# A change to a kernel

A Trainium2 kernel in raw Bass. Each change is traced through the code before it is run; then its result is given, and at the end why.

## The inputs

From the reference program:

~~~python
D_MODEL = 1024
BATCH = 1
SEQ = 512
DEPTH = 1
MIX_WIDTH = D_MODEL
DA_HEADS = 4
DA_QK_DIM = 64
DA_V_DIM = 2 * DA_QK_DIM
DA_WIDTH = DA_HEADS * DA_V_DIM
RET_HEADS = 4
RET_QK_DIM = 64
RET_V_DIM = 2 * RET_QK_DIM
RET_WIDTH = RET_HEADS * RET_V_DIM
Q_BLOCK = 128
RET_CHUNK = 128
EPS = 1e-6
DA_Q_COLS = DA_HEADS * 2 * DA_QK_DIM
DA_K_COLS = DA_HEADS * 2 * DA_QK_DIM
DA_V_COLS = DA_WIDTH
DA_G_COLS = DA_WIDTH
RET_Q_COLS = RET_HEADS * RET_QK_DIM
RET_K_COLS = RET_HEADS * RET_QK_DIM
RET_V_COLS = RET_WIDTH
RET_G_COLS = RET_WIDTH
IN_WIDTH = DA_Q_COLS + DA_K_COLS + DA_V_COLS + DA_G_COLS + RET_Q_COLS + RET_K_COLS + RET_V_COLS + RET_G_COLS
CONV_WIDTH = D_MODEL
CONV_K = 3
N_Q_HEADS = 16
N_KV_HEADS = 4
HEAD_DIM = 64
ATTN_WIDTH = N_Q_HEADS * HEAD_DIM
KV_WIDTH = N_KV_HEADS * HEAD_DIM
WINDOW = 128
BLOCK = 128
N_BRANCHES = 2
NEG_INF = -1e30
IN_COLS = sum(IN_SIZES)
SPLIT_POINTS = tuple(int(c) for c in np.cumsum(IN_SIZES)[:-1])
_drawn_inputs = setup_inputs
def setup_inputs(seed=0):
    out = dict(first_inputs(seed))
    for name, value in second_inputs(seed + 1).items():
        if name != "x":
            out[name + "_2"] = value
    return out
def setup_inputs(seed=0):
    import zlib
    import numpy as np
    out = dict(_drawn_inputs(seed))
    spreads = {}
    factors = {'norm_w': 3.102,
     'q_norm_w': 8.0,
     'k_norm_w': 8.0,
     'lambda_q1': 64.0,
     'lambda_q2': 3.71,
     'lambda_k2': 5.695,
     'subln_w': 8.0,
     'q_norm_g_2': 39.417,
     'k_norm_g_2': 33.595,
     'sinks_2': 64.0,
     'gate_b_2': 64.0,
     'norm_g_2': 3.589}
    for name, (base, spread) in spreads.items():
        noise = np.random.default_rng([zlib.crc32(name.encode()), seed]).standard_normal(out[name].shape)
        drawn = base * np.exp(spread * noise) if base else spread * noise
        out[name] = __import__('jax').numpy.asarray(drawn.astype(out[name].dtype))
    for name, factor in factors.items():
        out[name] = (out[name] * factor).astype(out[name].dtype)
    return out
~~~

## The kernel

This version passes the check below. Parts that the changes do not touch are left out, as marked.

~~~python
from contextlib import ExitStack
import concourse.bass as bass
from concourse import mybir
F32 = mybir.dt.float32
F32R = mybir.dt.float32r
I32 = mybir.dt.int32
ALU = mybir.AluOpType
ACT = mybir.ActivationFunctionType
AXX = mybir.AxisListType.X
P = 128
S = 512
ST = S // P
D = 1024
KC = D // P
EPS = 1e-6
LAMBDA_INIT = 0.8 - 0.6
HD = 64
QK_SCALE = HD ** -0.5
DA_HEADS = 4
RET_HEADS = 4
KV_HEADS = 4
GROUP = 4
TAB = (2 * ST - 1) * P
CENTRE = (ST - 1) * P
BIG = 1e30
R_GATE = 3 * KC
R_KW = R_GATE + 2 * KC
ROWS = R_KW + 5
SLOTS = 4
RSQRT_SEED = 0x5F3759DF
NAT, TRA = "natural", "transposed"
(U_K, U_Q, U_V, U_RQK, U_RV, U_GA, U_GR, U_O0, U_O1, U_KV, U_Q20, U_Q21, U_Z0, U_Z1) = range(14)
U_CONV = 14
U_GATE_A = U_CONV + KC
U_GATE_B = U_GATE_A + KC // 2
U_OUT = U_GATE_B + KC // 2
UNITS = U_OUT + 2
PIECES = 4 * UNITS
# ... lines 39 to 57 left out
UNIT = [unit_columns(u) for u in range(UNITS)]
NATURAL_BEFORE = [sum(UNIT[v][0] == NAT for v in range(u)) for u in range(UNITS)]
DA_STEPS = DA_HEADS * ST
WIN_STEPS = ST * KV_HEADS
DA_FIRST = 4 * U_RQK
RET_FIRST = DA_STEPS + 6
WIN_FIRST = 4 * U_Z0 + 5
XS_HOOKS = (9, 10, 11, 12, 13, 14, 20, 21)
TURNS = [("KT", U_Q, 0), ("QT", U_V, 0), ("KT2", U_Q20, 0), ("QT2", U_Q21, 0), ("QT2", U_Z0, 4)]
def steps_after(n, half):
# ... lines 68 to 77 left out
    for b, unit in enumerate((U_K, U_KV)):
# ... lines 79 to 86 left out
    if 2 <= i < 2 + 2 * KC and i % 2 == 0:
        out.append(("GATE", i // 2 - 1))
    for kind, unit, first in TURNS:
        j = 2 * (n - 4 * unit) + half - 3
        if 0 <= j < 4:
            out.append((kind, first + j))
    i = 2 * (n - 4 * U_KV) + half
    if i in XS_HOOKS:
        out.append(("XS", XS_HOOKS.index(i)))
    if (n, half) == (4 * U_V + 3, 0):
        out.append(("DECAYS", 0))
    g = 2 * (n - DA_FIRST) + half
    if 3 <= g < DA_STEPS + 3:
# ... lines 100 to 127 left out
    k, phase = divmod(2 * (n - WIN_FIRST) + half, 3)
# ... lines 129 to 141 left out
    if 0 <= i < 2 * KC and i % 2 == 0:
        out.append(("OS", i // 2))
    return out
STEPS = {(n, half): steps_after(n, half) for n in range(PIECES) for half in range(2)}
BANK_T_USERS = ("KT", "QT", "TW", "F", "KT2", "QT2", "TP")
T_USE = {}
for _n in range(PIECES):
    for _half in range(2):
        for _step in STEPS[(_n, _half)]:
            if _step[0] in BANK_T_USERS:
                T_USE[_step] = len(T_USE)
def tiles_done(n, half):
    u, q = divmod(n, 4)
    if UNIT[u][0] == TRA:
        return [(u, q)] if half == 1 else []
    return [(u, 2 * half), (u, 2 * half + 1)] if q == 3 else []
def build(nc, a):
    with ExitStack() as ctx:
        def sb(name, shape, dt=F32, stack=ctx):
            return stack.enter_context(nc.sbuf_tensor(name, shape, dt))
        def sem(name):
            return ctx.enter_context(nc.semaphore(name))
# ... lines 164 to 175 left out
        qws = sb("qws", [P, 1]); q2ws = sb("q2ws", [P, 1]); sub_s = sb("sub_s", [P, 1])
# ... lines 177 to 185 left out
        rs_x = sb("rs_x", [P, 2, ST])
        ssq = sb("ssq", [P, 4]); ssq_half = sb("ssq_half", [P, 4, 2])
        rs_v = sb("rs_v", [P, 32]); rs_y = sb("rs_y", [P, 32]); rs_t = sb("rs_t", [P, 32])
# ... lines 189 to 191 left out
        den2 = sb("den2", [P, 4, 4]); sink_e = sb("sink_e", [P, 4, 4]); rec2 = sb("rec2", [P, 4, 4])
        conv_w = cols[:, 0:R_GATE].rearrange("p (k t) -> p k t", k=3)
        gate_b = cols[:, R_GATE:R_KW]
        kw, qw, k2w, q2w, sub_w = (cols[:, r:r + 1] for r in range(R_KW, ROWS))
# ... lines 196 to 203 left out
        q_stack = sb("q_stack", [P, 2 * DA_HEADS, S], F32R, stack=scoring)
        scoring.close()
        q_decay = sb("q_decay", [P, ST, RET_HEADS, 2, HD], stack=one)
        q_decT = sb("q_decT", [P, RET_HEADS, S], stack=one)
        dup = ExitStack()
        heads_dup = sb("heads_dup", [P, ST, 16 * HD], stack=dup)
        dup.close()
        va = sb("va", [P, ST, 512], stack=one)
        rqk = sb("rqk", [P, ST, 512], stack=one)
# ... lines 213 to 217 left out
        sq = sb("sq", [P, S], stack=one)
# ... lines 219 to 225 left out
        k_hi2, k_lo2 = mix_hi, mix_lo
# ... lines 227 to 232 left out
        stage = prob[:].rearrange("p a b s -> p (a b) s")
# ... lines 234 to 246 left out
        k_dup = sb("k_dup", [P, ST, S], stack=turning)
# ... lines 248 to 253 left out
        prob2 = sb("prob2", [P, 2, GROUP, 256], stack=two)
        pT = sb("pT", [P, 2, GROUP, P], stack=two)
        sq2 = sb("sq2", [P, S], stack=two)
# ... lines 257 to 266 left out
        def q2(h):
            if h < 8:
                return q2_stack[:, h, :].rearrange("p (s q) -> p s q", s=ST)
            return (yc_hi if h < 12 else yc_lo)[:, 2:2 + ST, (h % 4) * P:(h % 4 + 1) * P]
        def halves(c):
            return (slice(0, HD), slice(HD, P))[::1 - 2 * c]
        stage2 = prob2[:].rearrange("p a b s -> p (a b s)").rearrange("p (t s) -> p t s", t=4)
        proj = ctx.enter_context(nc.psum_tensor("proj", [P, SLOTS, S], F32))
        score = ctx.enter_context(nc.psum_tensor("score", [P, 2, S], F32))
        bank_t = ctx.enter_context(nc.psum_tensor("bank_t", [P, S], F32))
        bank_o = ctx.enter_context(nc.psum_tensor("bank_o", [P, S], F32))
        def o2_heads(rows_, odd):
            return bank_o[rows_, :].rearrange("p (c odd q) -> p c odd q", c=2, odd=2)[:, :, odd, :]
# ... lines 280 to 304 left out
        heads_done = sem("heads_done")
        qk_hi_done = sem("qk_hi_done")
# ... lines 307 to 317 left out
        th_done = sem("th_done"); mixed = sem("mixed")
        scores2 = sem("scores2"); score2_read = sem("score2_read"); neg_max2 = sem("neg_max2")
        exp2_done = sem("exp2_done"); weight2_done = sem("weight2_done")
        v2_hi_done = sem("v2_hi_done"); pT_done = sem("pT_done"); pT_hi_done = sem("pT_hi_done"); pT_split = sem("pT_split")
        av2_done = sem("av2_done")
        o2_low = sem("o2_low")
        o2_summed = sem("o2_summed")
# ... lines 325 to 329 left out
        def wait_tile(eng, u, j):
            if UNIT[u][0] == NAT and j < 3:
                eng.wait_ge(natural_done, 3 * NATURAL_BEFORE[u] + j + 1)
            else:
                eng.wait_ge(piece_done, 4 * u + j + 1)
        def wait_evacuated(eng, u, j):
            eng.wait_ge(evacuated[j], u + 1)
        def bank(u, j):
            return proj[:, j, :]
        map_banks = [bank_t[:], bank_o[:]]
        xt_banks = [score[:, 0, :], score[:, 1, :], bank_o[:], bank_t[:]]
        N_PARAMS = 18
        block = ctx.enter_context(nc.Block())
        @block.sync
        def _(sp):
            def load_piece(n):
                u, q = divmod(n, 4)
                kind, cols = UNIT[u]
                if kind == NAT:
                    w, c = cols[0]
                    src = a[w][0, 256 * q:256 * q + 256, c:c + 512].rearrange("(k p) c -> p k c", p=P)
                    dst = w_raw[:, n % SLOTS, :].rearrange("p (k c) -> p k c", k=2)
                else:
                    w, c = cols[q]
                    src = a[w][0, :, c:c + P].rearrange("(k p) c -> p k c", p=P)
                    dst = w_raw[:, n % SLOTS, :].rearrange("p (k c) -> p k c", k=KC)
                sp.dma_start(dst, src).then_inc(raw_landed[n % SLOTS], 16)
            for s in range(ST):
                sp.dma_start(x_in[:, s, :], a["x"][0, s * P:(s + 1) * P, :]).then_inc(x_landed[s], 16)
                if s == 1:
                    load_piece(0)
            def load_parameters():
                sp.dma_start(rows[0:R_GATE, :], a["conv_w_2"][0].rearrange("k (t p) -> (k t) p", p=P)).then_inc(params, 16)
                sp.dma_start(rows[R_GATE:R_KW, :], a["gate_b_2"].rearrange("o (t p) -> (o t) p", p=P)).then_inc(params, 16)
                for i, w in enumerate(("k_norm_w", "q_norm_w", "k_norm_g_2", "q_norm_g_2")):
                    for h in range(2):
                        sp.dma_start(rows[R_KW + i:R_KW + i + 1, h * HD:(h + 1) * HD], a[w]).then_inc(params, 16)
                sp.dma_start(rows[ROWS - 1:ROWS, :], a["subln_w"]).then_inc(params, 16)
                for i, w in enumerate(("lambda_q1", "lambda_q2", "lambda_k1", "lambda_k2")):
                    sp.dma_start(lam_v[:, i, :], a[w][0, :].partition_broadcast(P)).then_inc(params, 16)
                for i, w in enumerate(("ret_decay_fwd", "ret_decay_bwd")):
                    sp.dma_start(dec[:, 4 * i:4 * i + 4], a[w][0, :].partition_broadcast(P)).then_inc(params, 16)
                sp.dma_start(sink[:], a["sinks_2"][0, :].partition_broadcast(P)).then_inc(params, 16)
            for n in range(1, PIECES):
                if n == SLOTS:
                    load_parameters()
                if n >= SLOTS:
                    sp.wait_ge(piece_done, n - SLOTS + 1)
                load_piece(n)
            for h in range(2):
                for s in range(ST):
                    wait_evacuated(sp, U_OUT + h, s)
                    sp.dma_start(a["out"][0, s * P:(s + 1) * P, h * 512:(h + 1) * 512],
                                 x1[:, s, h * 512:(h + 1) * 512]).then_inc(out_written, 16)
            sp.wait_ge(out_written, 16 * 2 * ST)
        @block.gpsimd
        def _(pool):
            pool.memset(ident[:], 0.0).then_inc(pool_chain, 1)
            pool.wait_ge(pool_chain, 1)
            pool.affine_select(out=ident[:], in_=ident[:], compare_op=ALU.not_equal, fill=1.0, base=0,
                               pattern=[[-1, P]], channel_multiplier=1).then_inc(setup, 1)
            pool.iota(table[:, 0, :].bitcast(I32), pattern=[[1, TAB]], base=-CENTRE, channel_multiplier=-1).then_inc(setup, 1)
            pool.memset(mask[:], 0.0).then_inc(pool_chain, 1)
            pool.wait_ge(pool_chain, 2)
            pool.affine_select(out=mask[:], in_=mask[:], compare_op=ALU.is_ge, fill=BIG, base=P,
                               pattern=[[-1, 2 * P]], channel_multiplier=1).then_inc(pool_chain, 1)
            pool.wait_ge(pool_chain, 3)
            pool.affine_select(out=mask[:], in_=mask[:], compare_op=ALU.is_ge, fill=BIG, base=-1,
                               pattern=[[1, 2 * P]], channel_multiplier=-1).then_inc(pool_chain, 1)
            pool.memset(own[:], 1.0).then_inc(pool_chain, 1)
            pool.wait_ge(pool_chain, 5)
            pool.affine_select(out=own[:], in_=own[:], compare_op=ALU.is_ge, fill=0.0, base=0,
                               pattern=[[1, P]], channel_multiplier=-1).then_inc(setup_mask, 1)
            def split(n, slot):
                pool.tensor_scalar(w_hi[:, slot, :], w_raw[:, slot, :], 1.0, 1.0, ALU.mult, ALU.mult).then_inc(hi_done, 1)
                pool.wait_ge(hi_done, n + 1)
                pool.tensor_tensor(w_lo[:, slot, :], w_raw[:, slot, :], w_hi[:, slot, :].bitcast(F32),
                                   ALU.subtract).then_inc(w_split, 1)
            for n in range(SLOTS):
                pool.wait_ge(raw_landed[n], 16)
                split(n, n)
            with pool.Fori(1, PIECES // SLOTS) as g:
                for slot in range(SLOTS):
                    pool.wait_ge(raw_landed[slot], 16 * g + 16)
                    pool.wait_ge(piece_done, SLOTS * g + slot - SLOTS + 1)
                    pool.sem_inc(slot_open, 1)
                    split(SLOTS * g + slot, slot)
        @block.scalar
        def _(act):
# ... lines 419 to 421 left out
            def done(ins):
                chain[0] += 1
                ins.then_inc(act_chain, 1)
                act.wait_ge(act_chain, chain[0])
            def take_xt(m):
                b, c = divmod(m, KC)
                act.wait_ge(xt_done, m + 1)
                if m == KC + 4:
                    act.wait_ge(ssq_done, 3 * ST)
                act.activation(x_raw[b][0][:, c, :], xt_banks[c % 4], ACT.Copy, scale=norm_cols[:, m:m + 1]).then_inc(xt_hi_done, 1)
            def row_squares(s):
                act.wait_ge(x_landed[s], 16)
                act.activation(sq_x[:, s, :], x_in[:, s, :], ACT.Square, accum_out=ssq[:, s:s + 1]).then_inc(ssq_done, 1)
# ... lines 435 to 442 left out
            def square(dst, src):
                if squares[0]:
                    act.wait_ge(sq_used, squares[0])
                act.activation(dst, src, ACT.Square).then_inc(sq_done, 1)
                squares[0] += 1
            def distance_table(h):
                act.activation(table[:, h % 2, :], diff[:], ACT.Abs, scale=2.0 ** (-8.0 * (h + 1) / DA_HEADS)).then_inc(distance_done, 1)
            last_tanh = ()
            def take_low(m):
                act.wait_ge(av2_done, m + 1)
                if m:
                    act.wait_ge(o2_gated, m)
                for odd in range(2):
                    act.activation(o2_sum[odd * HD:(odd + 1) * HD, :, :], o2_heads(slice(HD, P), odd), ACT.Copy).then_inc(o2_low, 1)
            def take_retention(m):
                act.wait_ge(rt_done, m + 1)
                if m == 6:
                    act.wait_ge(av_done, DA_STEPS)
                dst = rkT[:, m, :] if m < 2 else q_decT[:, m - 2, :] if m < 6 else rqT[:, m - 6, :]
                act.activation(dst, score[:, m % 2, :], ACT.Copy).then_inc(rt_free, 1)
            for n in range(PIECES):
                for half in range(2):
# ... lines 465 to 467 left out
                    for u, j in tiles_done(n, half):
# ... lines 469 to 474 left out
                        if u in (U_K, U_Q):
                            if u == U_Q:
                                act.wait_ge(heads_done, ST)
                            act.wait_ge(rs_done, 1)
                            act.activation(stage[:, j, :], b, ACT.Copy, scale=rs_x[:, 0, j:j + 1]).then_inc(evacuated[j], 1)
                            wait_evacuated(act, u, j)
                            square(sq[:], stage[:, j, :])
                        elif u == U_V:
                            act.wait_ge(t_done, T_USE[("KT", 3)] + 1)
                            act.activation(va[:, j, :], b, ACT.Copy, scale=rs_x[:, 0, j:j + 1]).then_inc(evacuated[j], 1)
                        elif u == U_RQK:
                            act.wait_ge(t_done, T_USE[("KT", 3)] + 1)
                            act.activation(rqk[:, j, 0:256], b[:, 0:256], ACT.Copy, scale=rs_x[:, 0, j:j + 1])
                            act.activation(rqk[:, j, 256:512], b[:, 256:512], ACT.Copy, scale=rs_k[:, j:j + 1]).then_inc(evacuated[j], 1)
                        elif u == U_RV:
                            act.activation(vr[:, j, :], b, ACT.Copy, scale=rs_x[:, 0, j:j + 1]).then_inc(evacuated[j], 1)
                        elif u in (U_GA, U_GR):
                            g = 4 * (u - U_GA) + j
                            wait_evacuated(act, u, j)
                            if g:
                                act.wait_ge(gates_done, g)
                            act.activation(th[:], gT[:, g, :], ACT.Tanh, scale=0.5).then_inc(th_done, 1)
                        elif u in (U_O0, U_O1):
                            h = u - U_O0
# ... lines 499 to 502 left out
                                           accum_out=ssq_half[:, j, h:h + 1]).then_inc(ssq_done, 1)
                        elif u == U_KV:
                            act.wait_ge(rs_done, 2)
                            done(act.activation(stage2[:, j, 0:256], b[:, 0:256], ACT.Copy, scale=rs_x[:, 1, j:j + 1]))
                            act.activation(v2[:, j, :, 0, :],
                                                b[:, 256:512].rearrange("p (h d) -> p h d", h=KV_HEADS),
                                                ACT.Copy, scale=rs_x[:, 1, j:j + 1]).then_inc(v2_hi_done, 1)
                            square(sq2[:, 0:256], stage2[:, j, 0:256])
                        elif u in (U_Q20, U_Q21):
                            if u == U_Q20:
                                act.wait_ge(heads_done, 8 + ST)
                            else:
                                act.wait_ge(t_done, T_USE[("QT2", 3)] + 1)
                            act.activation(stage2[:, j, :], b, ACT.Copy, scale=rs_x[:, 1, j:j + 1]).then_inc(evacuated[j], 1)
                            wait_evacuated(act, u, j)
                            square(sq2[:], stage2[:, j, :])
                        elif U_CONV <= u < U_GATE_A and j == 0:
                            if u > U_CONV:
                                wait_evacuated(act, u - 1, 1)
                            act.activation(vt[:], b, ACT.Copy).then_inc(evacuated[0], 1)
                        else:
                            if U_CONV < u <= U_GATE_A and last_tanh[0] < U_GATE_A:
# ... lines 525 to 528 left out
                            if u < U_GATE_A:
                                act.activation(th2[:], b, ACT.Tanh, scale=0.5).then_inc(th_done, 1)
                            else:
                                t = 2 * ((u - U_GATE_A) % (KC // 2)) + j // 2 + (KC if u >= U_GATE_B else 0)
                                act.activation(th2[:], b, ACT.Tanh, bias=half_b[:, t:t + 1], scale=0.5).then_inc(evacuated[j], 1)
                    for kind, m in STEPS[(n, half)]:
                        if kind == "XT":
                            take_xt(m)
                        elif kind == "RS_ROW":
                            act.wait_ge(rs_turned, m + 1)
                            act.activation(rs_row[m], bank_o[:], ACT.Copy).then_inc(rs_row_done, 1)
                        elif kind == "ROWS":
                            act.wait_ge(dec_abs, 1)
                            act.activation(dec_e[:], dec_a[:], ACT.Exp, scale=-1.0).then_inc(dec_exp, 1)
                            act.wait_ge(lam_sum, 1)
                            act.activation(lam_e[:], lam_s[:], ACT.Exp).then_inc(lam_exp, 1)
                        elif kind == "KT":
                            if m == 0:
                                act.wait_ge(weights_ready, 1)
                            act.wait_ge(t_done, T_USE[(kind, m)] + 1)
                            for mp in range(2):
                                act.activation(k_hi2[:, 2 * m + mp, :], map_banks[mp], ACT.Copy, scale=kw).then_inc(qk_hi_done, 1)
                        elif kind == "QT":
                            act.wait_ge(t_done, T_USE[(kind, m)] + 1)
                            for mp in range(2):
                                here, _ = halves(mp)
                                act.activation(q_stack[here, 2 * m + mp, :], bank_t[here, :], ACT.Copy, scale=qws[here, :]).then_inc(qk_hi_done, 1)
                        elif kind == "TW":
                            act.wait_ge(t_done, T_USE[(kind, m)] + 1)
                            if m >= 2:
                                act.wait_ge(av_done, m - 1)
                            act.activation(wT[:, m % 2, :], bank_t[:], ACT.Copy).then_inc(t_free, 1)
                        elif kind == "S":
                            act.wait_ge(neg_max, m + 1)
                            for mp in range(2):
                                act.activation(prob[:, m % 2, mp, :], prob[:, m % 2, mp, :], ACT.Exp,
                                               bias=neg_mx[:, m % 2, mp:mp + 1],
                                               accum_out=den[:, m % 2, mp:mp + 1]).then_inc(exp_done, 1)
                            if m % ST == 0 and ST <= m < DA_STEPS - ST:
                                distance_table(m // ST + 1)
# ... lines 569 to 583 left out
                        elif kind == "KT2":
                            act.wait_ge(t_done, T_USE[(kind, m)] + 1)
                            act.activation(k2_hi[:, m, :], bank_t[:], ACT.Copy, scale=k2w).then_inc(qk2_hi_done, 1)
                        elif kind == "QT2":
                            act.wait_ge(t_done, T_USE[(kind, m)] + 1)
                            for c in range(2):
                                here, _ = halves(c)
                                act.activation(q2(2 * m + c)[here, :, :], bank_t[here, :].rearrange("p (s q) -> p s q", s=ST),
                                               ACT.Copy, scale=q2ws[here, :]).then_inc(qk2_hi_done, 1)
                        elif kind == "S2":
                            if m >= 2:
# ... lines 595 to 597 left out
                                act.activation(prob2[:, m % 2, r, 0:P], prob2[:, m % 2, r, 0:P], ACT.Exp,
                                               bias=neg_m2[:, m % 4, r:r + 1], accum_out=den2[:, m % 4, r:r + 1])
                            act.activation(sink_e[:, m % 4, :], sink_m[:, m % 4, :], ACT.Exp).then_inc(exp2_done, 1)
                        elif kind == "AV2" and m >= WIN_STEPS - 2:
                            take_low(m)
                        elif kind == "TP":
                            tiles = 1 if m < KV_HEADS else 2
                            act.wait_ge(pT_done, m + 1)
                            if m:
                                act.wait_ge(av2_done, m)
                            act.activation(pT_hi[:, 0:tiles, :, :], pT[:, 0:tiles, :, :], ACT.Copy).then_inc(pT_hi_done, 1)
                    if (n, half) == (4 * U_V, 0):
                        act.wait_ge(diff_done, 1)
# ... lines 611 to 621 left out
        def _(dve):
            chain = [0]
            def done(ins):
                chain[0] += 1
                ins.then_inc(dve_chain, 1)
                dve.wait_ge(dve_chain, chain[0])
            def rsqrt(n, width):
                v, y, t = rs_v[:, 0:n], rs_y[:, 0:n], rs_t[:, 0:n]
                done(dve.tensor_scalar(v, v, 1.0 / width, EPS, ALU.mult, ALU.add))
                done(dve.tensor_scalar(t.bitcast(I32), v.bitcast(I32), 1, None, ALU.logical_shift_right))
                done(dve.tensor_scalar(y.bitcast(I32), t.bitcast(I32), -1.0, float(RSQRT_SEED), ALU.mult, ALU.add))
                for _ in range(3):
                    done(dve.scalar_tensor_tensor(out=t, in0=y, scalar=-0.5, in1=y, op0=ALU.mult, op1=ALU.mult))
                    done(dve.tensor_tensor(t, t, v, ALU.mult))
                    done(dve.scalar_tensor_tensor(out=y, in0=t, scalar=1.5, in1=y, op0=ALU.add, op1=ALU.mult))
            def take_xt_low(m):
                b, c = divmod(m, KC)
                dve.wait_ge(xt_hi_done, m + 1)
                dve.scalar_tensor_tensor(out=x_raw[b][1][:, c, :], in0=xt_banks[c % 4], scalar=norm_cols[:, m:m + 1],
                                         in1=x_raw[b][0][:, c, :].bitcast(F32), op0=ALU.mult, op1=ALU.subtract).then_inc(xt_split, 1)
# ... lines 642 to 693 left out
            sums = [0]
            def head_sums(dst, buf, heads):
                sums[0] += 1
                dve.wait_ge(sq_done, sums[0])
                dve.tensor_reduce(dst, buf.rearrange("p (h d) -> p h d", h=heads), AXX, ALU.add).then_inc(sq_used, 1)
            tanhs = [KC]
            def take_tiles(n, half):
                for u, j in tiles_done(n, half):
                    b = bank(u, j)
                    if u in (U_K, U_Q, U_KV, U_Q20, U_Q21):
                        heads = 4 if u == U_KV else 8
                        st, buf = (stage, sq) if u < U_KV else (stage2, sq2)
                        if u == U_KV:
                            dve.wait_ge(v2_hi_done, j + 1)
                            dve.scalar_tensor_tensor(out=v2[:, j, :, 1, :], in0=b[:, 256:512].rearrange("p (h d) -> p h d", h=KV_HEADS),
                                                     scalar=rs_x[:, 1, j:j + 1], in1=v2[:, j, :, 0, :].bitcast(F32),
                                                     op0=ALU.mult, op1=ALU.subtract).then_inc(evacuated[j], 1)
                        head_sums(rs_v[:, heads * j:heads * j + heads], buf[:, 0:heads * HD], heads)
                        if j == 3:
                            dve.wait_ge(sq_used, sums[0])
                            rsqrt(4 * heads, HD)
                            for s in range(ST):
                                y = rs_y[:, heads * s:heads * s + heads]
                                src = st[:, s, 0:heads * HD].rearrange("p (h d) -> p h d", h=heads)
                                if u in (U_K, U_KV):
                                    dst = (k_dup if u == U_KV else heads_dup)[:, s, :]
                                    dve.tensor_tensor(
                                        dst.rearrange("p (h c d) -> p h c d", h=heads, c=2),
                                        src.unsqueeze(2).broadcast_to([P, heads, 2, HD]),
                                        y.unsqueeze(2).unsqueeze(3).broadcast_to([P, heads, 2, HD]), ALU.mult).then_inc(heads_done, 1)
                                else:
                                    dve.tensor_tensor(src, src, y.unsqueeze(2).broadcast_to([P, heads, HD]),
                                                      ALU.mult).then_inc(heads_done, 1)
                    elif u in (U_GA, U_GR):
                        wait_tile(dve, u, j)
# ... lines 729 to 783 left out
            def take_steps(n, half):
                for kind, m in STEPS[(n, half)]:
                    if kind == "XT":
                        take_xt_low(m)
                    elif kind == "RS_X":
# ... lines 789 to 794 left out
                        if m == 0:
                            dve.tensor_scalar(rs_k[:], rs_y[:, 0:ST], QK_SCALE, None, ALU.mult)
                        dve.tensor_copy(rs_x[:, m, :], rs_y[:, 0:ST]).then_inc(rs_done, 1)
                        dve.memset(ones[m], 1.0)
                        dve.tensor_tensor(diag[m].rearrange("p (s r) -> p s r", s=ST), ident[:].unsqueeze(1).broadcast_to([P, ST, P]),
                                          rs_y[:, 0:ST].unsqueeze(2).broadcast_to([P, ST, P]), ALU.mult).then_inc(diag_done, 1)
                        dve.wait_ge(diag_done, m + 1)
                    elif kind == "ROWS":
# ... lines 803 to 805 left out
                    elif kind in ("KT", "QT"):
                        for mp in range(2):
                            here, there = halves(mp)
                            dve.wait_ge(qk_hi_done, 2 * T_USE[(kind, m)] + mp + 1)
                            if kind == "KT":
                                low = dve.scalar_tensor_tensor(out=k_lo2[:, 2 * m + mp, :], in0=map_banks[mp], scalar=kw,
                                                               in1=k_hi2[:, 2 * m + mp, :].bitcast(F32), op0=ALU.mult, op1=ALU.subtract)
                            else:
                                low = dve.scalar_tensor_tensor(out=q_stack[there, 2 * m + mp, :], in0=bank_t[here, :], scalar=qws[here, :],
                                                               in1=q_stack[here, 2 * m + mp, :].bitcast(F32), op0=ALU.mult, op1=ALU.subtract)
                        low.then_inc(t_free, 1)
                    elif kind == "KT2":
                        dve.wait_ge(qk2_hi_done, m + 1)
                        dve.scalar_tensor_tensor(out=k2_lo[:, m, :], in0=bank_t[:], scalar=k2w, in1=k2_hi[:, m, :].bitcast(F32),
                                                 op0=ALU.mult, op1=ALU.subtract).then_inc(t_free, 1)
                    elif kind == "QT2":
                        for c in range(2):
                            here, there = halves(c)
                            dve.wait_ge(qk2_hi_done, KV_HEADS + 2 * m + c + 1)
                            low = dve.scalar_tensor_tensor(out=q2(2 * m + c)[there, :, :], in0=bank_t[here, :].rearrange("p (s q) -> p s q", s=ST),
                                                           scalar=q2ws[here, :], in1=q2(2 * m + c)[here, :, :].bitcast(F32),
                                                           op0=ALU.mult, op1=ALU.subtract)
                        low.then_inc(t_free, 1)
                    elif kind == "XS":
                        dve.wait_ge(rs_row_done, 2)
# ... lines 831 to 924 left out
                    elif kind == "S2":
# ... lines 926 to 930 left out
                        if m >= 2:
                            dve.wait_ge(t_done, T_USE[("TP", m - 2)] + 1)
                        for r in range(GROUP):
                            last = dve.tensor_tensor_reduce(
# ... lines 935 to 943 left out
                    elif kind == "W2":
                        dve.wait_ge(exp2_done, m + 1)
                        done(dve.tensor_tensor(den2[:, m % 4, :], den2[:, m % 4, :], sink_e[:, m % 4, :], ALU.add))
                        done(dve.reciprocal(rec2[:, m % 4, :], den2[:, m % 4, :]))
                        w = prob2[:, m % 2, :, 0:P]
                        dve.tensor_tensor(w, w, rec2[:, m % 4, :].unsqueeze(2).broadcast_to([P, GROUP, P]), ALU.mult).then_inc(weight2_done, 1)
                    elif kind == "TP":
                        dve.wait_ge(t_done, T_USE[(kind, m)] + 1)
                        if m:
                            dve.wait_ge(pT_split, m)
# ... lines 954 to 959 left out
                    elif kind == "TL":
                        tiles = 1 if m < KV_HEADS else 2
                        dve.wait_ge(pT_hi_done, m + 1)
                        dve.tensor_tensor(pT_lo[:, 0:tiles, :, :], pT[:, 0:tiles, :, :], pT_hi[:, 0:tiles, :, :].bitcast(F32),
                                          ALU.subtract).then_inc(pT_split, 1)
                    elif kind == "AG":
                        i, j = divmod(m, KV_HEADS)
                        for c in (2 * j, 2 * j + 1):
                            wait_evacuated(dve, U_Z0 + c // 4, c % 4)
                        for odd in range(2):
                            r = slice(odd * HD, (odd + 1) * HD)
                            dve.wait_ge(o2_low, 2 * m + odd + 1)
                            dve.tensor_tensor(o2_sum[r, :, :], o2_heads(slice(0, HD), odd), o2_sum[r, :, :], ALU.add).then_inc(o2_summed, 1)
                        dve.wait_ge(o2_summed, 2 * m + 2)
                        g2 = gT2[:, 2 * j:2 * j + 2, i * P:(i + 1) * P]
                        dve.scalar_tensor_tensor(out=g2, in0=o2_sum[:], scalar=0.5, in1=g2, op0=ALU.mult, op1=ALU.mult).then_inc(o2_gated, 1)
                    elif kind == "OS":
                        dve.wait_ge(o2_gated, WIN_STEPS)
                        done(dve.tensor_copy(o2_hi[:, m, :], gT2[:, m, :]))
                        dve.tensor_tensor(o2_lo[:, m, :], gT2[:, m, :], o2_hi[:, m, :].bitcast(F32), ALU.subtract).then_inc(o2_split, 1)
            for n in range(PIECES):
                for half in range(2):
                    if n < WIN_FIRST:
                        take_tiles(n, half)
                    take_steps(n, half)
                    if n >= WIN_FIRST:
                        take_tiles(n, half)
        @block.tensor
        def _(pe):
            def products(out, left, right, first, last):
                pe.matmul(out, left[0], right[0], start=first, stop=False)
                pe.matmul(out, left[0], right[1], start=False, stop=False)
                return pe.matmul(out, left[1], right[0], start=False, stop=last)
            def transposes(step, sources, outs):
                if step[0] == "TP" and step[1]:
                    pe.wait_ge(pT_done, step[1])
                elif T_USE[step]:
                    pe.wait_ge(t_free, T_USE[step])
                for src, dst in zip(sources, outs):
                    last = pe.transpose(dst, src, ident[:])
                last.then_inc(t_done, 1)
            def quarters(t):
                return [t[:, c * P:(c + 1) * P] for c in range(4)]
            def step(kind, m):
# ... lines 1004 to 1013 left out
                elif kind == "RS_ROW":
                    pe.wait_ge(diag_done, m + 1)
                    pe.wait_ge(xt_split, KC * m + KC - 1)
                    pe.matmul(bank_o[:], ones[m], diag[m], start=True, stop=True).then_inc(rs_turned, 1)
                elif kind == "ROWS":
                    pe.wait_ge(params, 16 * N_PARAMS)
                    pe.wait_ge(xt_split, KC)
                    pe.transpose(bank_t[:, 0:ROWS], rows[:], ident[0:ROWS, 0:ROWS]).then_inc(rows_turned, 1)
                elif kind in ("KT", "QT"):
                    pe.wait_ge(heads_done, ST if kind == "KT" else 2 * ST)
                    if kind == "KT":
                        transposes((kind, m), [heads_dup[:, s, (2 * m + mp) * P:(2 * m + mp + 1) * P]
                                               for mp in range(2) for s in range(ST)], quarters(bank_t) + quarters(bank_o))
                    else:
                        transposes((kind, m), [stage[:, s, m * P:(m + 1) * P] for s in range(ST)], quarters(bank_t))
                elif kind == "S":
                    h, i = divmod(m, ST)
                    if m == 0:
                        pe.wait_ge(t_free, T_USE[("QT", 3)] + 1)
                    else:
                        pe.wait_ge(score_read, 2 * m)
# ... lines 1035 to 1042 left out
                elif kind == "AV":
                    h, i = divmod(m, ST)
                    pe.wait_ge(t_free, T_USE[("TW", m)] + 1)
                    if m == 0:
                        for j in range(ST):
# ... lines 1048 to 1205 left out
_INS = ["x", "norm_w", "w_in", "q_norm_w", "k_norm_w", "lambda_q1", "lambda_k1", "lambda_q2", "lambda_k2", "subln_w",
        "ret_decay_fwd", "ret_decay_bwd", "w_out", "norm_g_2", "w_in_2", "conv_w_2", "q_norm_g_2", "k_norm_g_2",
        "sinks_2", "w_conv_out_2", "w_attn_out_2", "gate_b_2", "w_out_2"]
def kernel(**inputs):
# ... lines 1210 to 1215 left out
    for name in _INS:
        v = _np.ascontiguousarray(inputs[name])
        arrays[f"in_{name}_dram"] = v
        args[name] = nc.dram_tensor(f"in_{name}_dram", v.shape, _mybir.dt.from_np(v.dtype), kind="ExternalInput").ap()
    args["out"] = nc.dram_tensor("out_0_dram", (1, S, D), _mybir.dt.float32, kind="ExternalOutput").ap()
# ... lines 1221 to 1224 left out
~~~

## The check

Each version is built for the chip and then run in the instruction-level simulator with its race detector on. The run must end, and the outputs must be finite and agree with the reference within bounds. A version can fail by a data race, a semaphore race, a deadlock, NaN or inf, wrong values, a read of memory that it has not written, or a refusal by the build. The simulator fills memory that was never written with NaN and refuses most reads of bytes that still belong to an earlier tile.

## Change 1, to the kernel above

~~~diff
--- before.py
+++ after.py
@@ -87,13 +87,13 @@
     if 2 <= i < 2 + 2 * KC and i % 2 == 0:
         out.append(("GATE", i // 2 - 1))
     for kind, unit, first in TURNS:
-        j = 2 * (n - 4 * unit) + half - 3
+        j = 2 * (n - 4 * unit) + half - (4 if kind == "QT" else 3)
         if 0 <= j < 4:
             out.append((kind, first + j))
     i = 2 * (n - 4 * U_KV) + half
     if i in XS_HOOKS:
         out.append(("XS", XS_HOOKS.index(i)))
-    if (n, half) == (4 * U_V + 3, 0):
+    if (n, half) == (3, 0):
         out.append(("DECAYS", 0))
     g = 2 * (n - DA_FIRST) + half
     if 3 <= g < DA_STEPS + 3:
@@ -142,6 +142,9 @@
     if 0 <= i < 2 * KC and i % 2 == 0:
         out.append(("OS", i // 2))
     return out
+def tiles_wait(n, half):
+    k, phase = divmod(2 * (n - WIN_FIRST) + half, 3)
+    return half == 1 and 0 <= k < WIN_STEPS + 2 and phase in (0, 1)
 STEPS = {(n, half): steps_after(n, half) for n in range(PIECES) for half in range(2)}
 BANK_T_USERS = ("KT", "QT", "TW", "F", "KT2", "QT2", "TP")
 T_USE = {}
@@ -206,7 +209,7 @@
         q_decay = sb("q_decay", [P, ST, RET_HEADS, 2, HD], stack=one)
         q_decT = sb("q_decT", [P, RET_HEADS, S], stack=one)
         dup = ExitStack()
-        heads_dup = sb("heads_dup", [P, ST, 16 * HD], stack=dup)
+        k_heads = sb("k_heads", [P, ST, 8 * HD], stack=dup)
         dup.close()
         va = sb("va", [P, ST, 512], stack=one)
         rqk = sb("rqk", [P, ST, 512], stack=one)
@@ -318,6 +321,7 @@
         th_done = sem("th_done"); mixed = sem("mixed")
         scores2 = sem("scores2"); score2_read = sem("score2_read"); neg_max2 = sem("neg_max2")
         exp2_done = sem("exp2_done"); weight2_done = sem("weight2_done")
+        rec2_done = sem("rec2_done")
         v2_hi_done = sem("v2_hi_done"); pT_done = sem("pT_done"); pT_hi_done = sem("pT_hi_done"); pT_split = sem("pT_split")
         av2_done = sem("av2_done")
         o2_low = sem("o2_low")
@@ -336,7 +340,7 @@
             eng.wait_ge(evacuated[j], u + 1)
         def bank(u, j):
             return proj[:, j, :]
-        map_banks = [bank_t[:], bank_o[:]]
+        turn_banks = [bank_t, bank_o]
         xt_banks = [score[:, 0, :], score[:, 1, :], bank_o[:], bank_t[:]]
         N_PARAMS = 18
         block = ctx.enter_context(nc.Block())
@@ -477,8 +481,9 @@
                                 act.wait_ge(heads_done, ST)
                             act.wait_ge(rs_done, 1)
                             act.activation(stage[:, j, :], b, ACT.Copy, scale=rs_x[:, 0, j:j + 1]).then_inc(evacuated[j], 1)
-                            wait_evacuated(act, u, j)
-                            square(sq[:], stage[:, j, :])
+                            if u == U_K:
+                                wait_evacuated(act, u, j)
+                                square(sq[:], stage[:, j, :])
                         elif u == U_V:
                             act.wait_ge(t_done, T_USE[("KT", 3)] + 1)
                             act.activation(va[:, j, :], b, ACT.Copy, scale=rs_x[:, 0, j:j + 1]).then_inc(evacuated[j], 1)
@@ -531,6 +536,10 @@
                             else:
                                 t = 2 * ((u - U_GATE_A) % (KC // 2)) + j // 2 + (KC if u >= U_GATE_B else 0)
                                 act.activation(th2[:], b, ACT.Tanh, bias=half_b[:, t:t + 1], scale=0.5).then_inc(evacuated[j], 1)
+                    if (n, half) == (4 * U_Q + 3, 1):
+                        for j in range(ST):
+                            wait_evacuated(act, U_Q, j)
+                            square(sq[:], stage[:, j, :])
                     for kind, m in STEPS[(n, half)]:
                         if kind == "XT":
                             take_xt(m)
@@ -547,7 +556,10 @@
                                 act.wait_ge(weights_ready, 1)
                             act.wait_ge(t_done, T_USE[(kind, m)] + 1)
                             for mp in range(2):
-                                act.activation(k_hi2[:, 2 * m + mp, :], map_banks[mp], ACT.Copy, scale=kw).then_inc(qk_hi_done, 1)
+                                here, there = halves(mp)
+                                for r in (here, there):
+                                    last = act.activation(k_hi2[r, 2 * m + mp, :], turn_banks[m % 2][here, :], ACT.Copy, scale=kw[here, :])
+                                last.then_inc(qk_hi_done, 1)
                         elif kind == "QT":
                             act.wait_ge(t_done, T_USE[(kind, m)] + 1)
                             for mp in range(2):
@@ -598,6 +610,11 @@
                                 act.activation(prob2[:, m % 2, r, 0:P], prob2[:, m % 2, r, 0:P], ACT.Exp,
                                                bias=neg_m2[:, m % 4, r:r + 1], accum_out=den2[:, m % 4, r:r + 1])
                             act.activation(sink_e[:, m % 4, :], sink_m[:, m % 4, :], ACT.Exp).then_inc(exp2_done, 1)
+                        elif kind == "W2":
+                            act.wait_ge(rec2_done, m + 1)
+                            for r in range(GROUP):
+                                last = act.activation(prob2[:, m % 2, r, 0:P], prob2[:, m % 2, r, 0:P], ACT.Copy, scale=rec2[:, m % 4, r:r + 1])
+                            last.then_inc(weight2_done, 1)
                         elif kind == "AV2" and m >= WIN_STEPS - 2:
                             take_low(m)
                         elif kind == "TP":
@@ -708,15 +725,19 @@
                             dve.scalar_tensor_tensor(out=v2[:, j, :, 1, :], in0=b[:, 256:512].rearrange("p (h d) -> p h d", h=KV_HEADS),
                                                      scalar=rs_x[:, 1, j:j + 1], in1=v2[:, j, :, 0, :].bitcast(F32),
                                                      op0=ALU.mult, op1=ALU.subtract).then_inc(evacuated[j], 1)
-                        head_sums(rs_v[:, heads * j:heads * j + heads], buf[:, 0:heads * HD], heads)
+                        for i in {0: (), 1: (), 2: (0, 1, 2), 3: (3,)}[j] if u == U_Q else (j,):
+                            head_sums(rs_v[:, heads * i:heads * i + heads], buf[:, 0:heads * HD], heads)
                         if j == 3:
                             dve.wait_ge(sq_used, sums[0])
                             rsqrt(4 * heads, HD)
                             for s in range(ST):
                                 y = rs_y[:, heads * s:heads * s + heads]
                                 src = st[:, s, 0:heads * HD].rearrange("p (h d) -> p h d", h=heads)
-                                if u in (U_K, U_KV):
-                                    dst = (k_dup if u == U_KV else heads_dup)[:, s, :]
+                                if u == U_K:
+                                    dve.tensor_tensor(k_heads[:, s, :].rearrange("p (h d) -> p h d", h=heads), src,
+                                                      y.unsqueeze(2).broadcast_to([P, heads, HD]), ALU.mult).then_inc(heads_done, 1)
+                                elif u == U_KV:
+                                    dst = k_dup[:, s, :]
                                     dve.tensor_tensor(
                                         dst.rearrange("p (h c d) -> p h c d", h=heads, c=2),
                                         src.unsqueeze(2).broadcast_to([P, heads, 2, HD]),
@@ -807,12 +828,11 @@
                         for mp in range(2):
                             here, there = halves(mp)
                             dve.wait_ge(qk_hi_done, 2 * T_USE[(kind, m)] + mp + 1)
-                            if kind == "KT":
-                                low = dve.scalar_tensor_tensor(out=k_lo2[:, 2 * m + mp, :], in0=map_banks[mp], scalar=kw,
-                                                               in1=k_hi2[:, 2 * m + mp, :].bitcast(F32), op0=ALU.mult, op1=ALU.subtract)
-                            else:
-                                low = dve.scalar_tensor_tensor(out=q_stack[there, 2 * m + mp, :], in0=bank_t[here, :], scalar=qws[here, :],
-                                                               in1=q_stack[here, 2 * m + mp, :].bitcast(F32), op0=ALU.mult, op1=ALU.subtract)
+                            dst, high, scale = (k_lo2, k_hi2, kw) if kind == "KT" else (q_stack, q_stack, qws)
+                            b = turn_banks[m % 2 if kind == "KT" else 0]
+                            for r in ((here, there) if kind == "KT" else (there,)):
+                                low = dve.scalar_tensor_tensor(out=dst[r, 2 * m + mp, :], in0=b[here, :], scalar=scale[here, :],
+                                                               in1=high[here, 2 * m + mp, :].bitcast(F32), op0=ALU.mult, op1=ALU.subtract)
                         low.then_inc(t_free, 1)
                     elif kind == "KT2":
                         dve.wait_ge(qk2_hi_done, m + 1)
@@ -944,9 +964,7 @@
                     elif kind == "W2":
                         dve.wait_ge(exp2_done, m + 1)
                         done(dve.tensor_tensor(den2[:, m % 4, :], den2[:, m % 4, :], sink_e[:, m % 4, :], ALU.add))
-                        done(dve.reciprocal(rec2[:, m % 4, :], den2[:, m % 4, :]))
-                        w = prob2[:, m % 2, :, 0:P]
-                        dve.tensor_tensor(w, w, rec2[:, m % 4, :].unsqueeze(2).broadcast_to([P, GROUP, P]), ALU.mult).then_inc(weight2_done, 1)
+                        dve.reciprocal(rec2[:, m % 4, :], den2[:, m % 4, :]).then_inc(rec2_done, 1)
                     elif kind == "TP":
                         dve.wait_ge(t_done, T_USE[(kind, m)] + 1)
                         if m:
@@ -982,7 +1000,9 @@
                     if n < WIN_FIRST:
                         take_tiles(n, half)
                     take_steps(n, half)
-                    if n >= WIN_FIRST:
+                    if half == 0 and tiles_wait(n - 1, 1):
+                        take_tiles(n - 1, 1)
+                    if n >= WIN_FIRST and not tiles_wait(n, half):
                         take_tiles(n, half)
         @block.tensor
         def _(pe):
@@ -993,6 +1013,9 @@
             def transposes(step, sources, outs):
                 if step[0] == "TP" and step[1]:
                     pe.wait_ge(pT_done, step[1])
+                elif step[0] == "KT":
+                    if step[1] >= 2:
+                        pe.wait_ge(t_free, T_USE[step] - 1)
                 elif T_USE[step]:
                     pe.wait_ge(t_free, T_USE[step])
                 for src, dst in zip(sources, outs):
@@ -1021,11 +1044,8 @@
                     pe.transpose(bank_t[:, 0:ROWS], rows[:], ident[0:ROWS, 0:ROWS]).then_inc(rows_turned, 1)
                 elif kind in ("KT", "QT"):
                     pe.wait_ge(heads_done, ST if kind == "KT" else 2 * ST)
-                    if kind == "KT":
-                        transposes((kind, m), [heads_dup[:, s, (2 * m + mp) * P:(2 * m + mp + 1) * P]
-                                               for mp in range(2) for s in range(ST)], quarters(bank_t) + quarters(bank_o))
-                    else:
-                        transposes((kind, m), [stage[:, s, m * P:(m + 1) * P] for s in range(ST)], quarters(bank_t))
+                    src = k_heads if kind == "KT" else stage
+                    transposes((kind, m), [src[:, s, m * P:(m + 1) * P] for s in range(ST)], quarters(turn_banks[m % 2 if kind == "KT" else 0]))
                 elif kind == "S":
                     h, i = divmod(m, ST)
                     if m == 0:
~~~

### Trace

1. The diff, in order.
 - `steps_after`: QT moves one half-step later, and DECAYS moves from (11,0) to (3,0).
 - `tiles_wait` is new: it marks half-1 slots with phase 0 or 1.
 - `heads_dup` (16 KiB per partition) becomes `k_heads` (8 KiB).
 - New semaphore `rec2_done`; `map_banks` becomes `turn_banks`.
 - ACT: U_Q squares into `sq` move to the end of (7,1).
 - ACT KT: four half-partition copies into `k_hi2`.
 - ACT W2: scales `prob2` by `rec2`.
 - DVE: U_Q sums are regrouped, U_K writes `k_heads`, KT lows go by halves, W2 stops at the reciprocal, and marked tiles are deferred.
 - PE: KT uses alternate banks with a new `t_free` wait.

2. Schedule. U_Q=1 gives KT 0..3 at (5,1), (6,0), (6,1), (7,0). U_V=2 gives QT 0..3 at (10,0), (10,1), (11,0), (11,1); the last was (11,0). Does `T_USE` renumber? KT stays 0..3 and QT 4..7, since DA starts at piece 12. S with m=0 waits `t_free` ≥ 8, the increment of QT 3. The hook for S is left out; with `DA_FIRST` = 12 the printed form puts it after (11,1).

3. KT data. Previously each map's 64 columns were duplicated before transposing. Now `src[:, s, m * P:(m + 1) * P]` puts head 2m in partitions 0-63 and head 2m+1 in 64-127. `halves(0)` is (low, high) and `halves(1)` is (high, low). ACT writes `k_hi2[r, 2 * m + mp, :]` for both r from `turn_banks[m % 2][here, :]`, so both halves receive map 2m+mp, as before. `kw` holds the weight twice through the `for h in range(2)` loads, so `kw[here, :]` is the same 64 values. Output partitions different from input partitions already occur in `take_low` on ACT and in QT on DVE.

4. KT low parts. DVE waits `2 * T_USE + mp + 1`. For m=0 these are 1 and 2; for m=3, 7 and 8. ACT increments once per mp, on the second copy; the Trainium skill describes ScalarE's queue as strict FIFO, and the completion increment sits on the later instruction. DVE reads only `high[here, ...]` and writes `k_lo2` in both halves. In0 is PSUM, and in1 and the scalar start in the same quadrant. Legal.

5. Banks. KT 0 and 2 use bank_t; 1 and 3 use bank_o. KT 2 waits `t_free` ≥ 1 and KT 3 ≥ 2, so each waits for the reader of its own bank. KT 1 has no `t_free` wait, but bank_o was formerly written at KT 0 with none, after the same `heads_done` wait. QT 0 waits ≥ 4, covering both banks. Can ACT and DVE collide? Within one m, DVE reads partitions 0-63 while ACT reads 64-127 of the same bank: different quadrants, which the Trainium skill's PSUM page says run cleanly. Across m the banks differ.

6. `k_heads` storage. Shape [128, 4, 512] fits m*128 up to 512. It starts where `heads_dup` did, and `va` covers it. ACT's first `va` write waits `T_USE[("KT", 3)] + 1` = 4, after the last transpose read. Later allocations are unchanged because `dup` was closed before them.

7. U_Q squares. At (7,0) tiles 0 and 1 are copied and DVE sums nothing. At (7,1) ACT copies tiles 2 and 3, then makes four squares. The first waits `sq_used` ≥ 4 (from U_K), the last ≥ 7. DVE at j=2 runs sums 5, 6, 7 and at j=3 sum 8, each waiting the matching `sq_done`. They alternate without a cycle; KT 3's DVE work is in (7,0), earlier on both queues. `heads_done` still reaches 8 for QT and 12 for U_Q20.

8. W2. DVE waits `exp2_done` ≥ m+1, adds, waits through `done`, and the reciprocal increments `rec2_done`. ACT waits m+1, so its own exps into `prob2` and the `rec2` write are both complete before the four copies. The last increments `weight2_done`, still once per m. Is `rec2` or `prob2` overwritten early? DVE's S2(m+2) waits `t_done` of TP m; PE's weight wait is in unprinted lines, but its count is unchanged. The removed `done` protected only DVE's own product, which is gone. `sink_e` and `den2` get reused at m+4, behind the same chain. A [P,1] pointer scale on ACT is already used for `rs_x`.

9. Deferral. WIN_FIRST=53. (52,1) gives k=-1, not deferred. (53,1): 1, phase 1, taken at (54,0). (54,1): 3, phase 0, taken at (55,0). (55,1): 5, phase 2, taken at once. The last deferred is (78,1): 51, k=17 phase 0, taken at (79,0). None is lost or doubled, and tile order is kept.

10. Does deferral close a cycle? ACT takes tiles before steps. ACT's tile (n,1) may need DVE's tile (n-1,1), at latest at the end of (n,0), whose steps need only ACT work through (n,0). ACT's W2 in (n,1) needs DVE steps, which stay ahead of the tile. AG with m=3 needs Z1 tiles 2 and 3, taken by (55,1); its hook is unprinted, but it follows S2, W2, TP and AV2 of the fourth window step, which starts at piece 57. PE reuses a proj bank four pieces later, well past half a piece of delay.

11. DECAYS at (3,0). `prepare_decays` and the ROWS hook are left out. It presumably needs `dec_exp`, from ACT's ROWS, which needs DVE's ROWS. Parameters are requested before sync waits on piece 0, so their arrival does not depend on later pieces. ROWS waits `xt_split` ≥ 8, reached before piece 3's contraction, so ROWS could precede DECAYS in the list; this is not shown. `rs_v` holds sums of U_K tiles 0 and 1 then; whether the decays borrow that scratch is not printed. No printed line yields a failure.

12. Weighing. Every visible hunk has its ordering lines. The riskiest new access is ACT's in-place scaling of `prob2`, closed by `act.wait_ge(rec2_done, m + 1)` and the unchanged `weight2_done` count. The remaining doubt is DECAYS' early place, where a deadlock or a scratch overlap would come from unseen lines. The forecast is a pass.

Verdict before the run: it passes the check (chance of passing: 69 in 100).

### Result

The version passed the check.

## Why change 1 passed

A near version deadlocked:

~~~text
DeadlockException: Deadlock detected!
simulate(): machine quiescent with 26 timeline(s) still parked — deadlock:
  core 0 I-175: parked on SemWait { wait: SyncWait { sync_type: semaphore, id: 117, ant_name: Some("piece_done"), wait_mode: sem_ge_imm, wait_value: Some(49), wait_reg: None }, receive_overhead_ns: 0 }
  core 0 I-2253: parked on SemWait { wait: SyncWait { sync_type: semaphore, id: 139, ant_name: Some("sq_done"), wait_mode: sem_ge_imm, wait_value: Some(25), wait_reg: None }, receive_overhead_ns: 7 }
[cut]
~~~

From that version to this one (the hunks that bear on the fault; 17 others are left out):

~~~diff
--- before.py
+++ after.py
@@ -88,5 +88,5 @@
         out.append(("GATE", i // 2 - 1))
     for kind, unit, first in TURNS:
-        j = 2 * (n - 4 * unit) + half - 4
+        j = 2 * (n - 4 * unit) + half - (4 if kind == "QT" else 3)
         if 0 <= j < 4:
             out.append((kind, first + j))
@@ -512,4 +520,6 @@
                                 act.wait_ge(t_done, T_USE[("QT2", 3)] + 1)
                             act.activation(stage2[:, j, :], b, ACT.Copy, scale=rs_x[:, 1, j:j + 1]).then_inc(evacuated[j], 1)
+                            wait_evacuated(act, u, j)
+                            square(sq2[:], stage2[:, j, :])
                         elif U_CONV <= u < U_GATE_A and j == 0:
                             if u > U_CONV:
~~~

In the passing version the delayed offset is confined to QT: `half - (4 if kind == "QT" else 3)`. QT 0..3 land at (10,0) to (11,1), while ACT's U_V tiles at (11,0) and (11,1) wait only for `T_USE[("KT", 3)] + 1`, and KT 3 is at (7,0). No ACT tile wait depends on a QT step later in its own queue.

The near version gave every kind the 4. For U_Q21 (pieces 44 to 47), QT2 2 then lands at (47,0) and QT2 3 at (47,1). ACT handles tiles before steps, and at (47,0) tile 0 waits `T_USE[("QT2", 3)] + 1`. PE's QT2 3 waits `t_free` from DVE's QT2 2, which waits `qk2_hi_done` from ACT's QT2 2, behind that stuck tile. This cycle is in the code. With 3, QT2 2 is at (46,1) and QT2 3 at (47,0), so the chain is already supplied.

The message fits: `piece_done` never reaches 49, so piece 48 is not finished, and a waiter likely in `head_sums` lacks `sq_done` 25. That this is Q21's tile 0 is likely, not shown; it needs eight squares on lines left out. The near version differs elsewhere too; those edits were not run alone.

On a chip. No chip run of this version is shown, and a pass in the simulator leaves that open.

The trace in hindsight. The forecast was right. Steps 2 to 10 carried it, closing the KT, W2 and deferral orders. Step 2 placed QT at (10,0) to (11,1) correctly but never tested that delay against ACT's tile waits, which is where the near version failed. Steps 7 and 10 lean on left-out `unit_columns` for which tiles finish together and for "four pieces later"; step 11 lean on the left-out decays code. The pass settles step 11's doubt about the early DECAYS for the simulator: neither a deadlock nor wrong values followed.

To carry over. When a step is moved later in a shared schedule, check each engine's waits on that step's completion that come before the step's predecessors in the same engine's queue; here half a slot on QT2 closed a cycle, while on QT it did not.
